# A change to a kernel

A Trainium2 kernel in raw Bass. Each change is traced through the code before it is run; then its result is given, and at the end why.

## The inputs

From the reference program:

~~~python
D_MODEL = 1024
BATCH = 1
SEQ = 256
DEPTH = 2
N_MEM = 256
N_MIXERS = 2
D_MIX = D_MODEL
ML_HEADS = 4
ML_HEAD_DIM = 192
ML_WIDTH = ML_HEADS * ML_HEAD_DIM
ML_CHUNK = 64
RG_WIDTH = 768
RG_BLOCKS = 8
RG_BLOCK_DIM = RG_WIDTH // RG_BLOCKS
RG_CONV = 4
RG_C = 8.0
XA_HEADS = 4
XA_HEAD_DIM = 64
XA_WIDTH = XA_HEADS * XA_HEAD_DIM
PEER_HEADS = 8
PEER_KEYS = 128
PEER_EXPERTS = PEER_KEYS * PEER_KEYS
PEER_HALF = 128
PEER_QDIM = 2 * PEER_HALF
PEER_TOPK = 16
PEER_TOK_BLOCK = 128
DN_ALPHA = (2 * DEPTH) ** 0.25
DN_BETA = (8 * DEPTH) ** -0.25
LN_EPS = 1e-5
N_A = (DEPTH + 1) // 2
N_B = DEPTH // 2
ML_IN = 4 * ML_WIDTH + 2 * ML_HEADS + XA_WIDTH
RG_IN = 2 * RG_WIDTH + XA_WIDTH
N_MIXERS_2 = 4
D_FF = 2816
EPS = 1e-6
S5_GROUP = 16
S5_GROUPS = D_MODEL // S5_GROUP
S5_STATE = 64
DT_MIN = 1e-3
DT_MAX = 1e-1
CONV_W = 31
GM_CHUNK = 128
GM_E = 2 * D_MODEL
GM_HEADS = 8
HEAD_DIM = 64
AT_HEADS = D_MODEL // HEAD_DIM
PATTERNS = ((128, 1), (512, 4), (2048, 16))
BLOCK = 128
def setup_inputs(seed=0):
    out = dict(first_inputs(seed))
    for name, value in second_inputs(seed + 1).items():
        if name != "x":
            out[name + "_2"] = value
    return out
def setup_inputs(seed=0):
    import zlib
    import numpy as np
    out = dict(_drawn_inputs(seed))
    spreads = {}
    factors = {'mlstm_norm_g': 8.0,
     'rglru_conv_b': 5.814,
     'rglru_b_a': 43.955,
     'rglru_b_x': 24.697,
     'peer_w_q': 5.595,
     'peer_subkeys': 5.583,
     'peer_u': 6.181,
     'peer_v': 5.592,
     's5_a_re_2': 200.0,
     's5_b_glu_2': 8.0,
     'cv_b_in_2': 8.0,
     'cv_dw_b_2': 5.117,
     'cv_ln_b_2': 8.0,
     'cv_b_out_2': 6.207,
     's5_a_im_2': 26.712,
     's5_log_dt_2': 28.576,
     's5_b_re_2': 37.168,
     's5_b_im_2': 36.848,
     's5_c_re_2': 37.264,
     's5_c_im_2': 37.32}
    for name, (base, spread) in spreads.items():
        noise = np.random.default_rng([zlib.crc32(name.encode()), seed]).standard_normal(out[name].shape)
        drawn = base * np.exp(spread * noise) if base else spread * noise
        out[name] = __import__('jax').numpy.asarray(drawn.astype(out[name].dtype))
    for name, factor in factors.items():
        out[name] = (out[name] * factor).astype(out[name].dtype)
    return out
~~~

## The kernel

This version passes the check below. Parts that the changes do not touch are left out, as marked.

~~~python
from contextlib import ExitStack
import numpy as np
import concourse.bass as bass
from concourse import mybir
ACT = mybir.ActivationFunctionType
ALU = mybir.AluOpType
AX = mybir.AxisListType.X
F32 = mybir.dt.float32
F32R = mybir.dt.float32r
U32 = mybir.dt.uint32
P = 128
S = 256
# ... lines 13 to 29 left out
PR_HEADS, PR_K = 8, 16
# ... lines 31 to 47 left out
class Steps:
    def __init__(self, who, found):
        self.who, self.found, self.n = who, found, 0
    def step(self, label=None):
        self.n += 1
        if label is not None:
            self.found[label] = (self.who, self.n)
        return 1
def weight_plan(A):
# ... lines 57 to 59 left out
    def rows(name, w, r0, k, p=P):
        plan.append((name, w[r0:r0 + k * p, :].rearrange("(k p) n -> p k n", p=p), p, k, w.shape[1]))
    def mix_out(i, p_main, k_main):
        w = A["w_out"][i]
        for c in range(k_main // 2):
            rows(f"wout{i}.{c}", w, 2 * c * p_main, 2, p_main)
        rows(f"wout{i}.x", w, k_main * p_main, 2)
# ... lines 67 to 72 left out
    def ffn(l, s):
# ... lines 74 to 76 left out
        for c in range(FF_T // 2):
            rows(f"w2.{l}{s}.{c}", A["ffn_w2_2"][l, s // 2], 256 * c, 2)
# ... lines 79 to 95 left out
    def outputs(t):
        for c in range(4):
            rows(f"wout1.{t}.{c}", A["w_out"][1], 256 * c, 2)
# ... lines 99 to 113 left out
    for l in range(DEPTH):
        ffn(l, 0)
        if l == 0:
# ... lines 117 to 120 left out
            for c in range(4):
                rows(f"s.out{c}", A["s5_w_out_2"][0], 256 * c, 2)
        else:
# ... lines 124 to 126 left out
            for c in range(4):
                rows(f"c.out{c}", A["cv_w_out_2"][0], 256 * c, 2)
# ... lines 129 to 131 left out
def slots_of(names, slots, start, fixed=()):
    at, last, fills = start, {}, {}
    place = {}
    for name in names:
# ... lines 136 to 139 left out
        else:
            if (name[:3] == "w1." or name in ("s.in0", "c.a0")) and at % 2:
                at += 1
            for first, slot in fixed:
                while name == first and at % slots != slot:
# ... lines 145 to 169 left out
def build(nc, A, out, known):
# ... lines 171 to 178 left out
    with ctx:
        base = {}
        def sb(name, shape, dt=F32):
            base[name] = -(-nc.sbuf_base // 32) * 32
            return ctx.enter_context(nc.sbuf_tensor(name, shape, dt))
        def over(name, which, at, *shape):
            return nc.alloc_sbuf_tensor_at(name, [P, *shape], F32R, offset=base[which] + 4 * at)
        names = (["pe_steps", "act_steps", "dve_steps", "pool_steps", "params", "tokens", "memory", "stored"]
                 + [f"weights{i}" for i in range(RING)] + [f"rows{i}" for i in range(ROWS)]
                 + [f"u_rows{i}" for i in range(U_SLOTS)] + [f"v_rows{i}" for i in range(V_SLOTS)]
                 + ["s5_b", "s5_c", "s5_c_im", "gate_blocks", "scores_home", "rows_home"])
        sems = {n: ctx.enter_context(nc.semaphore(n)) for n in names}
        pe_steps, act_steps, dve_steps, pool_steps, params, tokens, memory, stored, s5_b, s5_c, s5_c_im = (
            sems[n] for n in ("pe_steps", "act_steps", "dve_steps", "pool_steps", "params", "tokens", "memory", "stored", "s5_b", "s5_c", "s5_c_im"))
        def by(label):
            who, n = known[label] if known is not None else ("pe_steps", 1)
            return sems[who], n
        def count_of(label):
            return by(label)[1]
        def landed(name, label):
            n = found.get(("count", name), 0) + 16
            found[("count", name)] = n
            found[label] = (name, n)
# ... lines 202 to 219 left out
        ps = ctx.enter_context(nc.psum_tensor("ps", [P, BANKS, 512], F32))
# ... lines 221 to 235 left out
        TE = Steps("pe_steps", found)
        AC = Steps("act_steps", found)
        VE = Steps("dve_steps", found)
# ... lines 239 to 254 left out
        def chunk(name, e=None):
# ... lines 256 to 261 left out
            if e is not None:
                engine_of[e.who].wait_ge(sems[f"weights{slot}"], 16 * fill)
            return ring[0:p, slot, 0:k * n].rearrange("p (k n) -> p k n", k=k)
        def mm(o, l, r, first, last):
            return pe.matmul(o, l, r, start=first, stop=last)
# ... lines 267 to 273 left out
        def act_split(name):
# ... lines 275 to 278 left out
            act.wait_ge(sems[f"weights{slot}"], 16 * fill)
            act.copy(parts(name)[0], flat(name, ring, slot)).then_inc(act_steps, AC.step("hi " + name))
        def dve_split(name):
# ... lines 282 to 284 left out
            dve.wait_ge(sems[f"weights{slot}"], 16 * fill)
# ... lines 286 to 296 left out
        def mm3(o, left, right, first, last):
            mm(o, left[0], right[0], first, False)
            mm(o, left[0], right[1], False, False)
            return mm(o, left[1], right[0], False, last)
        def row(name, e):
# ... lines 302 to 305 left out
            engine_of[e.who].wait_ge(sems[f"rows{i % ROWS}"], 16 * (i // ROWS + 1))
# ... lines 307 to 435 left out
        def dve_ln_joined(t, rows):
            dve.tensor_tensor(x_tok[:, t, :], x_tok[:, t, :], rows, ALU.add).then_inc(dve_steps, VE.step())
        def dve_ln_sum(t, rows):
            dve.scalar_tensor_tensor(x_tok[:, t, :], x_tok[:, t, :], ALPHA, rows, ALU.mult, ALU.add).then_inc(dve_steps, VE.step())
# ... lines 440 to 445 left out
        def dve_ln_scaled(t, b, label):
            dve.scalar_tensor_tensor(x_tok[:, t, :], x_tok[:, t, :], ln_std[:, t:t + 1], row(b, VE), ALU.mult, ALU.add).then_inc(
                dve_steps, VE.step(label))
        def dve_mix_ln(i, t):
# ... lines 450 to 463 left out
            if (i, t) == (0, 0):
                for half in range(2):
                    v = x_tok[:, t, 512 * half:512 * half + 512]
                    dve.scalar_tensor_tensor(v, v, ln_std[:, t:t + 1], row(b, VE)[:, 512 * half:512 * half + 512], ALU.mult, ALU.add).then_inc(
                        dve_steps, VE.step(("x xp0.0 first", "x xp0.0")[half]))
# ... lines 469 to 472 left out
        def dve_peer_ln(i, t, part):
# ... lines 474 to 490 left out
            else:
# ... lines 492 to 499 left out
                if (i, t) == (DEPTH - 1, 0):
                    found["read value rows"] = found["acc peer1.0 read"]
# ... lines 502 to 505 left out
        def x_transposed(name, e, out_of, scale=None, func=None):
            for c in range(KD // 2):
# ... lines 508 to 511 left out
                if scale is None:
                    dst = out_of[:, 2 * c:2 * c + 2, :].rearrange("p a b -> p (a b)")
                    ins = act.copy(dst, o) if e is AC else dve.tensor_copy(dst, o)
                    ins.then_inc(sems[e.who], e.step(f"read {name}.{c}"))
                else:
                    for k in range(2):
# ... lines 518 to 522 left out
                        ins.then_inc(sems[e.who], e.step(f"read {name}.{c}"))
# ... lines 524 to 536 left out
        def sp_weights():
            for i, (name, src, p, k, n) in enumerate(chunks):
# ... lines 539 to 548 left out
                if name in HOMES:
                    home = "scores_home" if name == "wq0.4" else "rows_home"
                    for part in range(2):
                        nc.sync.dma_start(home_of(name)[:, part], src[:, 4 * part:4 * part + 4, :]).then_inc(sems[home], landed(home, f"chunk {name}"))
# ... lines 553 to 558 left out
                if name == "r.ai":
                    nc.sync.wait_ge(dve_steps, count_of("gate blocks cleared"))
                    for gate, w in enumerate((A["rglru_w_a"][0], A["rglru_w_x"][0])):
                        blocks = ring[:, slot, 896 * gate:896 * gate + 896].rearrange("p (a c) -> p a c", a=2)
                        for pair, pieces in ((blocks, GATE_PIECES), (gate_corners[:, 2 * gate:2 * gate + 2, :], GATE_CORNERS)):
                            for b, r0, r1, c0, c1, row_at, col_at in pieces:
                                nc.sync.dma_start(pair[row_at:row_at + r1 - r0, :, col_at:col_at + c1 - c0],
                                                  w[b::4, r0:r1, c0:c1].rearrange("g i j -> i g j")).then_inc(
                                    sems["gate_blocks"], landed("gate_blocks", "gate blocks loaded"))
                    continue
                nc.sync.dma_start(ring[0:p, slot, 0:k * n].rearrange("p (k n) -> p k n", k=k), src).then_inc(sems[f"weights{slot}"], landed(f"weights{slot}", f"chunk {name}"))
# ... lines 570 to 690 left out
        def act_m_split(c):
# ... lines 692 to 694 left out
            act.wait_ge(sems[f"weights{slot}"], 16 * fill)
            act.copy(m_hi_slots[M_SLOT[c]], flat(f"m.{c}", ring, slot)).then_inc(act_steps, AC.step(f"hi m.{c}"))
        def dve_m_split(c):
            slot, fill, _ = ring_at[f"m.{c}"]
            dve.wait_ge(act_steps, count_of(f"hi m.{c}"))
            dve.wait_ge(sems[f"weights{slot}"], 16 * fill)
# ... lines 701 to 1027 left out
        def pe_head_in_halves():
# ... lines 1029 to 1034 left out
            def half_scores(half):
                pe.wait_ge(act_steps, count_of(f"read first pq{half}"))
                o = open_tile(f"first ps{half}")
                mm(o[:, 0:P], qT[:, 0, half, tokens_of(0)], skT[:, half, :], True, True).then_inc(pe_steps, TE.step(f"tile first ps{half}"))
            query(open_tile("first pq0"), 0, range(KD)).then_inc(pe_steps, TE.step("tile first pq0"))
            o = open_tile("first pq1")
            query(o, 1, range(5))
            half_scores(0)
            query(o, 1, range(5, KD)).then_inc(pe_steps, TE.step("tile first pq1"))
# ... lines 1044 to 1119 left out
        def pe_row_spread(J, k):
            for name, i in rows_at.items():
                if SPREAD_AT.get(i) == J and k in (12, 13):
                    if k == 12:
                        pe.wait_ge(sems[f"rows{i % ROWS}"], 16 * (i // ROWS + 1))
# ... lines 1125 to 1133 left out
        def pe_peers():
# ... lines 1135 to 1140 left out
            for J in range(STEPS):
# ... lines 1142 to 1144 left out
                for k in range(PR_K):
# ... lines 1146 to 1151 left out
                    if J == STEPS - 1 and k == 0:
                        use_banks(0, 1, 2, 3)
                        last_in[0] = last_in[1] = "value rows"
# ... lines 1155 to 1159 left out
                    pe.wait_ge(sems[f"v_rows{g % V_SLOTS}"], 16 * (g // V_SLOTS + 1))
# ... lines 1161 to 1166 left out
        def coef_part(J, k):
            if 0 < J < STEPS - 1:
                return slice(0, PR_K), ""
            return (slice(0, 8), " first") if k < 8 else (slice(8, PR_K), "")
# ... lines 1171 to 1196 left out
        def act_peers():
# ... lines 1198 to 1206 left out
            for t in range(TT):
# ... lines 1208 to 1214 left out
                if t == 0:
                    for half, kind in ((0, "pq"), (0, "ps"), (1, "pq"), (1, "ps")):
                        o = tile_of(AC, f"first {kind}{half}")
                        dst = qT[:, 0, half, tokens_of(0)] if kind == "pq" else sc[:, 0, P * half:P * half + P]
                        act.copy(dst, o[:, 0:P]).then_inc(act_steps, AC.step(f"read first {kind}{half}"))
# ... lines 1220 to 1281 left out
        def dve_numbers(J, picks, label):
# ... lines 1283 to 1301 left out
            dve.scalar_tensor_tensor(ix[J % 4][:, picks].bitcast(U32), ids[:, 0, picks], float(PR_KEYS), ids[:, 1, picks], ALU.mult, ALU.add).then_inc(
                dve_steps, VE.step(label))
            dve.wait_ge(dve_steps, VE.n)
        def dve_select(J):
# ... lines 1306 to 1313 left out
            for p in range(2):
                if J == 0:
                    dve.wait_ge(act_steps, count_of(f"read first ps{p}"))
# ... lines 1317 to 1324 left out
            if J == 0:
                flat_cand, first, second = cand.rearrange("p a b -> p (a b)"), slice(0, 8), slice(8, PR_K)
                dve_top8(fv[b], fi[b].bitcast(U32), flat_cand, first)
                dve_numbers(J, first, "ix 0 first")
                dve.match_replace(flat_cand, fv[b][:, first], flat_cand, NEG).then_inc(dve_steps, VE.step())
# ... lines 1330 to 1366 left out
        def dve_dots(J, k0, k1):
# ... lines 1368 to 1373 left out
            for k in range(k0, k1):
                g = PR_K * J + k
                dve.wait_ge(sems[f"u_rows{g % U_SLOTS}"], 16 * (g // U_SLOTS + 1))
# ... lines 1377 to 1392 left out
        def dve_value_rows():
            J = STEPS - 1
            dve.wait_ge(act_steps, count_of("x scaled"))
            for k in range(DVE_FROM, PR_K):
                g = PR_K * J + k
                dve.wait_ge(sems[f"v_rows{g % V_SLOTS}"], 16 * (g // V_SLOTS + 1))
# ... lines 1399 to 1473 left out
        def pool_peers():
            def gather(J, k, ring_, sem_, slots, used, table):
# ... lines 1476 to 1478 left out
                pool.indirect_dma_start(ring_[:, g % slots, :], None, table,
                                                  bass.IndirectOffsetOnAxis(ix[J % 4][:, k:k + 1].bitcast(U32), 0),
                                                  element_offset=0).then_inc(sems[f"{sem_}{g % slots}"], landed(f"{sem_}{g % slots}", f"{sem_} {g}"))
            def values(J, k):
# ... lines 1483 to 1489 left out
                if J == STEPS - 1:
                    first = PR_K * (J - 1)
                    if k < 4:
                        return [first + k]
                    return [first + 2 * k - 4, first + 2 * k - 3] if k < 12 else [first + k + 8]
                return [at] if k >= 8 else []
            for J in range(STEPS + 1):
# ... lines 1497 to 1506 left out
                for k in range(PR_K):
                    if J == 0 and k in (0, 8):
                        pool.wait_ge(dve_steps, count_of("ix 0" if k else "ix 0 first"))
# ... lines 1510 to 1558 left out
        def pe_gate_pair(t, pair):
            if t == 0 and pair == 0:
                pe.wait_ge(sems["gate_blocks"], count_of("gate blocks loaded"))
# ... lines 1562 to 1582 left out
        def pe_tile_scores(t, side):
# ... lines 1584 to 1586 left out
            rows = slice(64 * side, 64 * side + 64)
            for pair in range(2):
                i = mm(o[:, 256 * pair:256 * pair + 256], xq_of(t)[rows, pair, :], k_mem[rows, 1, pair, :], True, True)
# ... lines 1590 to 1807 left out
        def pe_tokens(n, t, warm=0):
            first = None
            if warm:
                first = open_tile(f"{n}t.{t}.0")
                keep_active(first, warm)
# ... lines 1813 to 1815 left out
            else:
                pe.wait_ge(dve_steps, count_of(f"x {n}.{t}" if (n, t) != ("xp0", 0) else "x xp0.0 first"))
                src = lambda k: x_tile(t, k)
            for half in range(2):
                if half and (n, t) == ("xp0", 0):
                    pe.wait_ge(dve_steps, count_of("x xp0.0"))
                o = first if warm and half == 0 else open_tile(f"{n}t.{t}.{half}")
# ... lines 1823 to 1881 left out
        def dve_boundary(n, nxt, src, tmp, ready, first=None):
            for t in range(TT):
                if first is not None:
                    first(t)
# ... lines 1886 to 1962 left out
        def act_ffn(l, s, nxt, after=()):
# ... lines 1964 to 1990 left out
        def dve_ffn(l, s, nxt, after=()):
# ... lines 1992 to 2071 left out
        S5_L = 4
        S5_C = S // S5_L
# ... lines 2074 to 2085 left out
        bbk = area(16384, S5_L, 2, S5_J, 16)
        cpu = area(20480, S5_L + 1, 2, S5_J, 16)
# ... lines 2088 to 2125 left out
        def pe_s5():
# ... lines 2127 to 2131 left out
            release("s.in1")
            def rows_c(part):
                pe.wait_ge((s5_c, s5_c_im)[part], count_of(f"s5 c{part} loaded"))
                for m in range(0, KD, 4):
                    if part and m:
                        pe.wait_ge(act_steps, count_of("read s.c00"))
                    o = c_turned(part, m)
                    for q in range(4):
                        i = pe.transpose(o[:, 128 * q:128 * q + 128], c_raw[:, part, m + q, :], ident[:, :])
                    i.then_inc(pe_steps, TE.step(f"tile s.c{part}{m}"))
            def rows_b(g):
                pe.wait_ge(act_steps, count_of(f"bbz {g}"))
                for part in range(2):
                    o = open_tile(f"s.b{part}.{g}")
                    for q in range(4):
                        i = pe.transpose(o[:, 128 * q:128 * q + 128], bbz[:, g % 2, part, q, :], ident[:, :])
                    i.then_inc(pe_steps, TE.step(f"tile s.b{part}.{g}"))
            def lags(g):
                pe.wait_ge(pool_steps, count_of(f"cp {g}"))
                o = open_tile(f"s.k{g}")
                for q in range(4):
                    for part in range(2):
                        i = mm(o[0:32, 128 * q:128 * q + 128], bbz[:, g % 2, part, q, 96:128], cp[g % 3][:, part, q, 0:128], part == 0, part == 1)
                i.then_inc(pe_steps, TE.step(f"tile s.k{g}"))
            def drive(g):
                o = open_tile(f"s.v{g}")
                if g == 0:
                    keep_active(o, 20)
                pe.wait_ge(act_steps, count_of(f"wb {g}"))
                if g % 2 == 0:
                    pe.wait_ge(*by(f"read s.u{g // 2}"))
                for part in range(2):
                    for q in range(4):
                        i = mm(o[:, 256 * part + 64 * q:256 * part + 64 * q + 64], wb[:, g % 2, part, q, :], u4[:, 4 * g + q, :], True, True)
                i.then_inc(pe_steps, TE.step(f"tile s.v{g}"))
            def outputs(g):
                pe.wait_ge(act_steps, count_of(f"read s.k{g}"))
                pe.wait_ge(pool_steps, count_of(f"state {g}"))
                for q in range(4):
                    at = 256 * (g % 2) + 64 * q
                    o = acc[:, g // 2, at:at + 64]
                    mm(o, tm[:, g % 2, q, :], u4[:, 4 * g + q, :], True, False)
                    for part in range(2):
                        i = mm(o[:, 1:64], cp[g % 3][:, part, q, 32:160], w_st[:, g % 2, part, q, 0:63], False, part == 1)
                i.then_inc(pe_steps, TE.step(f"s.y {g}"))
            pe.wait_ge(dve_steps, count_of("acc ffn00 read"))
            rows_c(0)
            for c in range(2, 4):
                if c < 3:
                    rows_c(c - 1)
                else:
                    rows_b(0)
                w = chunk(f"s.in{c}", TE)
                pe_columns(f"s.u{c}", w, x_fm)
                release(f"s.in{c}")
            for g in range(S5_G):
                drive(g)
                if g + 1 < S5_G:
                    rows_b(g + 1)
                lags(g)
                if g:
                    outputs(g - 1)
            glu = [open_tile("s.g0")]
            keep_active(glu[0], 22)
            outputs(S5_G - 1)
            def glu_half(c, half, ks):
                w = chunk(f"s.glu{c}", TE)
                for k in ks:
                    if c == 0 and half == 0 and k % 4 == 0:
                        pe.wait_ge(dve_steps, count_of(f"y dve {k // 4}"))
                        pe.wait_ge(act_steps, count_of(f"y act {k // 4}"))
                    i = mm(glu[c][:, 256 * half:256 * half + 256], w[:, k, half * P:half * P + P], y_fm[:, k, :], k == 0, k == KD - 1)
                return i
            for c in range(4):
                if c:
                    glu.append(open_tile(f"s.g{c}"))
                glu_half(c, 0, range(4))
            for c in range(4):
                glu_half(c, 0, range(4, KD))
                glu_half(c, 1, range(KD)).then_inc(pe_steps, TE.step(f"tile s.g{c}"))
# ... lines 2212 to 2225 stand in the diff
            return dst, src
        def dve_s5_skip(g):
            o = tile_of(VE, f"s.k{g}")[0:32, :].rearrange("p (q n) -> p q n", q=4)[:, :, 0:32]
            dve.tensor_tensor(o, o, d_eye[0:32, 4 * g:4 * g + 4, :], ALU.add).then_inc(dve_steps, VE.step(f"skip {g}"))
        def act_s5_lags(g):
            act.wait_ge(dve_steps, count_of(f"skip {g}"))
            o = tile_of(AC, f"s.k{g}")[0:32, :].rearrange("p (q n) -> p q n", q=4)
            if g >= 2:
                act.wait_ge(pe_steps, count_of(f"s.y {g - 2}"))
            for m in range(S5_L):
                act.copy(tm[32 * m:32 * m + 32, g % 2, :, 32 * m:P], o[:, :, 0:P - 32 * m]).then_inc(act_steps, AC.step(f"read s.k{g}"))
        def act_s5_bbz(g):
            if g >= 2:
                act.wait_ge(pe_steps, count_of(f"tile s.k{g - 2}"))
            for part in range(2):
                for two in range(2):
                    r = slice(64 * two, 64 * two + 64)
                    dst = bbz[r, g % 2, part, :, :].rearrange("p q (m two h) -> p two q m h", m=S5_L, two=2)[:, two, :, :, :]
                    act.copy(dst, bbk[r, :, part, 4 * g:4 * g + 4, :].rearrange("p m j h -> p j m h")).then_inc(act_steps, AC.step(f"bbz {g}"))
        def act_s5_wb(g):
            if g >= 2:
                act.wait_ge(pe_steps, count_of(f"tile s.v{g - 2}"))
            for part in range(2):
                o = tile_of(AC, f"s.b{part}.{g}")
                act.copy(wb[:, g % 2, part, :, :].rearrange("p a b -> p (a b)"), o).then_inc(act_steps, AC.step(f"read s.b{part}.{g}"))
            found[f"wb {g}"] = (AC.who, AC.n)
        def act_s5_whole(g):
            act.wait_ge(pool_steps, count_of(f"ang {g}"))
            act.activation(whole, ang[g % 2], ACT.Copy, bias=ROUND).then_inc(act_steps, AC.step())
            act.wait_ge(act_steps, AC.n)
            act.activation(whole, whole, ACT.Copy, bias=-ROUND).then_inc(act_steps, AC.step(f"whole {g}"))
        def act_s5_cs(g):
            act.wait_ge(pool_steps, count_of(f"turn {g}"))
            if g >= 2:
                act.wait_ge(dve_steps, count_of(f"s.q {g - 2}"))
            b = g % 2
            act.activation(cs[:, b, 1, :, :], ang[b], ACT.Sin, scale=TWO_PI / 2).then_inc(act_steps, AC.step())
            act.wait_ge(act_steps, AC.n)
            act.activation(cs[:, b, 1, :, :], cs[:, b, 1, :, :], ACT.Square).then_inc(act_steps, AC.step())
            act.wait_ge(act_steps, AC.n)
            act.activation(cs[:, b, 0, :, :], cs[:, b, 1, :, :], ACT.Copy, scale=-2.0, bias=1.0).then_inc(act_steps, AC.step())
            act.wait_ge(act_steps, AC.n)
            act.activation(cs[:, b, 1, :, :], ang[b], ACT.Sin, scale=TWO_PI).then_inc(act_steps, AC.step(f"cs {g}"))
        def act_s5_params():
            act.wait_ge(dve_steps, count_of("log dt"))
            act.activation(s5v(V_DT), col_s5[:, 64:96], ACT.Exp).then_inc(act_steps, AC.step("dt"))
            act.wait_ge(dve_steps, count_of("dt re"))
            act.activation(s5v(V_MAG), s5v(V_MAG), ACT.Exp).then_inc(act_steps, AC.step("mag"))
            act.wait_ge(dve_steps, count_of("angle"))
            act.activation(s5v(V_SIN), s5v(V_ANG), ACT.Sin, scale=TWO_PI).then_inc(act_steps, AC.step())
            act.activation(s5v(V_COS), s5v(V_ANG), ACT.Sin, scale=TWO_PI / 2).then_inc(act_steps, AC.step("sines"))
        def act_s5():
            n = "mid01"
            def c_copies(part):
                for m in range(0, KD, 4):
                    act.wait_ge(pe_steps, count_of(f"tile s.c{part}{m}"))
                    o = c_turned(part, m).rearrange("p (j two h) -> p two j h", two=2, h=16)
                    for two in range(2):
                        r = slice(64 * two, 64 * two + 64)
                        act.activation(cpu[r, 0, part, 4 * m:4 * m + 16, :], o[r, two, :, :], ACT.Copy,
                                       scale=-1.0 if part else 1.0).then_inc(act_steps, AC.step(f"read s.c{part}{m}"))
            act_s5_whole(0)
            act_s5_cs(0)
            u4_rows(AC, 0)
            c_copies(0)
            act_s5_whole(1)
            c_copies(1)
            found["cpu 0"] = (AC.who, AC.n)
            act.wait_ge(dve_steps, count_of("b powers"))
            act.wait_ge(pool_steps, count_of("s5 cleared"))
            act_s5_bbz(0)
            u4_rows(AC, 1)
            act_s5_cs(1)
# ... lines 2299 to 2304 stand in the diff
                    act.activation(y_lo[half][:, 8 * (b % 2):8 * (b % 2) + 8, :], acc[:, b, :].rearrange("p (j c) -> p j c", c=S5_C),
                                   ACT.Gelu_apprx_tanh).then_inc(act_steps, AC.step(f"y gelu {b}"))
            def rows_y(half, qs):
                act.wait_ge(act_steps, AC.n)
                act.wait_ge(pe_steps, count_of("s.y 5"))
                for q in qs:
                    for l in range(S5_L):
                        dst, src = y_rows(l, q, half)
                        act.copy(dst, src).then_inc(act_steps, AC.step(f"y act {half}"))
            for g in range(S5_G):
                if g + 1 < S5_G:
                    act_s5_wb(g + 1)
                if g + 2 < S5_G:
                    act_s5_bbz(g + 2)
                if 0 < g < S5_G - 1:
                    act_s5_cs(g + 1)
                act_s5_lags(g)
                if g + 2 < S5_G:
                    act_s5_whole(g + 2)
                if g == S5_G - 2:
                    act.activation(spare, spare, ACT.Gelu_apprx_tanh).then_inc(act_steps, AC.step())
                    gelus(0)
                    rows_y(0, (2,))
            rows_y(0, (3,))
            gelus(1)
            rows_y(1, (3,))
            act.wait_ge(act_steps, AC.n)
            act.wait_ge(pool_steps, count_of(f"cp {S5_G - 1}"))
            act_split("s.out0")
            act_split("s.out1")
            for c in range(4):
                o = tile_of(AC, f"s.g{c}")
                for k in range(2):
                    m = 2 * c + k
                    act.activation(sgm[:, m, :], o[:, S * k:S * k + S], ACT.Sigmoid, bias=col[:, COL_GLU + m:COL_GLU + m + 1]).then_inc(act_steps, AC.step(f"read s.g{c}"))
                if c in (1, 2):
                    act_split(f"s.out{c + 1}")
            for name in ffn_chunks(0, 2)[:2]:
                act_split(name)
            act_boundary(n, "ffn02", acc_half, 1.0, acc_ready(n), area(4096, D))
        def pool_s5_cp(g):
            if g >= 3:
                pool.wait_ge(pe_steps, count_of(f"s.y {g - 3}"))
            for two in range(2):
                pool.wait_ge(pool_steps, PO.n)
                for part in range(2):
                    r = slice(64 * two, 64 * two + 64)
                    dst = cp[g % 3][r, part, :, :].rearrange("p q (l two h) -> p two q l h", l=S5_L + 1, two=2)[:, two, :, :, :]
                    pool.tensor_copy(dst, cpu[r, :, part, 4 * g:4 * g + 4, :].rearrange("p l j h -> p j l h")).then_inc(pool_steps, PO.step(f"cp {g}"))
            pool.wait_ge(pool_steps, PO.n)
        def pool_s5_ang(g):
            if g >= 2:
                pool.wait_ge(act_steps, count_of(f"cs {g - 2}"))
            pool.tensor_tensor(ang[g % 2], s5v(V_ANG4)[:, 4 * g:4 * g + 4].unsqueeze(2).to_broadcast([P, 4, S5_C]),
                               t_row[:, 0:S5_C].unsqueeze(1).to_broadcast([P, 4, S5_C]), ALU.mult).then_inc(pool_steps, PO.step(f"ang {g}"))
        def pool_s5_turn(g):
            pool.wait_ge(act_steps, count_of(f"whole {g}"))
            pool.tensor_tensor(ang[g % 2], ang[g % 2], whole, ALU.subtract).then_inc(pool_steps, PO.step(f"turn {g}"))
        def pool_s5():
            pool_s5_loads()
            pool.wait_ge(dve_steps, count_of("angle4"))
            pool_s5_ang(0)
            pool_s5_turn(0)
            pool_s5_ang(1)
            pool.memset(bbz, 0.0).then_inc(pool_steps, PO.step())
            pool.memset(tm, 0.0).then_inc(pool_steps, PO.step("s5 cleared"))
            pool.memset(cp_first, 0.0).then_inc(pool_steps, PO.step())
            pool_s5_turn(1)
            pool.wait_ge(act_steps, count_of("cpu 0"))
            pool.wait_ge(dve_steps, count_of("s5 powers"))
            c_power(pool, PO, 4, p_tmp1, p_tmp2)
            pool.wait_ge(dve_steps, count_of("c powers"))
            pool_s5_cp(0)
            pool.wait_ge(pe_steps, count_of("tile s.u3"))
            pool.memset(cp_third, 0.0).then_inc(pool_steps, PO.step())
            for g in range(S5_G + 1):
                b = g % 2
                if g:
                    if g >= 3:
                        pool.wait_ge(pe_steps, count_of(f"s.y {g - 3}"))
# ... lines 2385 to 2404 left out
        def c_power(eng, E, k, t1, t2):
            states = near_states if E is VE else of_states
            eng.tensor_tensor(t1, cpu[:, 0, :, :, :], states(V_AR[k]), ALU.mult).then_inc(sems[E.who], E.step())
            eng.tensor_tensor(t2, cpu[:, 0, :, :, :], states(V_AI[k]), ALU.mult).then_inc(sems[E.who], E.step())
            eng.wait_ge(sems[E.who], E.n)
            eng.tensor_tensor(cpu[:, k, 0, :, :], t1[:, 0, :, :], t2[:, 1, :, :], ALU.add).then_inc(sems[E.who], E.step())
            eng.tensor_tensor(cpu[:, k, 1, :, :], t1[:, 1, :, :], t2[:, 0, :, :], ALU.subtract).then_inc(sems[E.who], E.step())
            eng.wait_ge(sems[E.who], E.n)
# ... lines 2413 to 2419 left out
        def dve_s5_params():
            re, im = col_s5[:, 0:32], col_s5[:, 32:64]
            V = s5v
            def two(out, a, b, op):
                dve.tensor_tensor(V(out), a, b, op).then_inc(dve_steps, VE.step())
            def done():
                dve.wait_ge(dve_steps, VE.n)
            dve.tensor_copy(V(V_TMP), col_s5[:, 64:96]).then_inc(dve_steps, VE.step("log dt"))
            two(V_DEN, re, re, ALU.mult)
            two(V_TMP2, im, im, ALU.mult)
            done()
            two(V_DEN, V(V_DEN), V(V_TMP2), ALU.add)
            done()
            dve.reciprocal(V(V_DEN), V(V_DEN)).then_inc(dve_steps, VE.step())
            dve.wait_ge(act_steps, count_of("dt"))
            dve.tensor_tensor(V(V_MAG), V(V_DT), re, ALU.mult).then_inc(dve_steps, VE.step("dt re"))
            two(V_ANG, V(V_DT), im, ALU.mult)
            done()
            dve.tensor_scalar(V(V_ANG), V(V_ANG), 1.0 / (2.0 * np.pi), None, ALU.mult).then_inc(dve_steps, VE.step())
            done()
            dve.tensor_scalar(V(V_TMP), V(V_ANG), ROUND, None, ALU.add).then_inc(dve_steps, VE.step())
            done()
            dve.tensor_scalar(V(V_TMP), V(V_TMP), ROUND, None, ALU.subtract).then_inc(dve_steps, VE.step())
            done()
            dve.tensor_tensor(V(V_ANG), V(V_ANG), V(V_TMP), ALU.subtract).then_inc(dve_steps, VE.step("angle"))
            done()
            dve.tensor_scalar(V(V_ANG4), V(V_ANG), float(S5_L), None, ALU.mult).then_inc(dve_steps, VE.step())
            done()
            dve.tensor_scalar(V(V_TMP3), V(V_ANG4), ROUND, None, ALU.add).then_inc(dve_steps, VE.step())
            done()
            dve.tensor_scalar(V(V_TMP3), V(V_TMP3), ROUND, None, ALU.subtract).then_inc(dve_steps, VE.step())
            done()
            dve.tensor_tensor(V(V_ANG4), V(V_ANG4), V(V_TMP3), ALU.subtract).then_inc(dve_steps, VE.step("angle4"))
            dve.tensor_tensor(d_eye[0:32, :, :], ident[0:32, 0:32].unsqueeze(1).to_broadcast([32, 32, 32]),
                              col_s5[0:32, 96:128].unsqueeze(2).to_broadcast([32, 32, 32]), ALU.mult).then_inc(dve_steps, VE.step("d eye"))
            dve.wait_ge(act_steps, count_of("sines"))
            dve.wait_ge(act_steps, count_of("mag"))
            two(V_MAG4, V(V_MAG), V(V_MAG), ALU.mult)
            two(V_COS, V(V_COS), V(V_COS), ALU.mult)
            done()
            dve.tensor_scalar(V(V_COS), V(V_COS), -2.0, 1.0, ALU.mult, ALU.add).then_inc(dve_steps, VE.step())
            two(V_AI[1], V(V_SIN), V(V_MAG), ALU.mult)
            two(V_MAG4, V(V_MAG4), V(V_MAG4), ALU.mult)
            done()
            two(V_AR[1], V(V_COS), V(V_MAG), ALU.mult)
            done()
            dve.tensor_scalar(V(V_COS), V(V_AR[1]), 1.0, None, ALU.subtract).then_inc(dve_steps, VE.step())
            two(V_TMP, V(V_AI[1]), im, ALU.mult)
            two(V_TMP2, V(V_AI[1]), re, ALU.mult)
            done()
            two(V_FR, V(V_COS), re, ALU.mult)
            two(V_FI, V(V_COS), im, ALU.mult)
            done()
            two(V_FR, V(V_FR), V(V_TMP), ALU.add)
            two(V_FI, V(V_TMP2), V(V_FI), ALU.subtract)
            done()
            two(V_FR, V(V_FR), V(V_DEN), ALU.mult)
            two(V_FI, V(V_FI), V(V_DEN), ALU.mult)
            for k, (i, j) in ((2, (1, 1)), (3, (2, 1)), (4, (2, 2))):
                two(V_TMP, V(V_AI[i]), V(V_AI[j]), ALU.mult)
                two(V_TMP2, V(V_AR[i]), V(V_AI[j]), ALU.mult)
                two(V_AR[k], V(V_AR[i]), V(V_AR[j]), ALU.mult)
                two(V_AI[k], V(V_AI[i]), V(V_AR[j]), ALU.mult)
                done()
                two(V_AR[k], V(V_AR[k]), V(V_TMP), ALU.subtract)
                two(V_AI[k], V(V_AI[k]), V(V_TMP2), ALU.add)
                done()
            found["s5 powers"] = (VE.who, VE.n)
        def dve_near_powers():
            dve.wait_ge(dve_steps, count_of("acc ffn00 read"))
            dve.tensor_copy(acc[:, 3, 0:288], skT[:, :, :].rearrange("p a b -> p (a b)")[:, 224:512]).then_inc(dve_steps, VE.step())
            dve.wait_ge(dve_steps, VE.n)
        def dve_s5():
            n = "mid01"
            dve_near_powers()
            dve.wait_ge(s5_b, count_of("s5 b loaded"))
            dve_times(bbk[:, 3, 0, :, :], bbk[:, 3, 1, :, :], b_raw, V_FR, V_FI)
            for k in range(1, S5_L):
                dve_times(bbk[:, 3 - k, 0, :, :], bbk[:, 3 - k, 1, :, :], bbk[:, 3, :, :, :], V_AR[k], V_AI[k])
                found["b powers"] = (VE.who, VE.n)
            dve.wait_ge(act_steps, count_of("cpu 0"))
# ... lines 2501 to 2507 stand in the diff
                    v = cs[:, 1 - b, :, :, :]
                    dve.wait_ge(dve_steps, count_of(f"scan {g - 1}"))
                    if g >= 3:
                        dve.wait_ge(pool_steps, count_of(f"state {g - 3}"))
                    dve.tensor_tensor(w_q1[:, 1 - b, :, :, :], w_sc[:, 1 - b, :, :, :], v, ALU.mult).then_inc(dve_steps, VE.step())
                    dve.tensor_tensor(w_q2[:, 1 - b, :, :, :], w_sc[:, 1 - b, :, :, :], swapped(v), ALU.mult).then_inc(dve_steps, VE.step(f"s.q {g - 1}"))
                if g < S5_G:
                    dve.wait_ge(act_steps, count_of(f"cs {g}"))
                    v = cs[:, b, :, :, :]
                    o = tile_of(VE, f"s.v{g}").rearrange("p (a q c) -> p a q c", a=2, q=4)
                    if g >= 2:
                        dve.wait_ge(pool_steps, count_of(f"in im {g - 2}"))
                    dve.tensor_tensor(w_t1[:, b, :, :, :], o, v, ALU.mult).then_inc(dve_steps, VE.step(f"t1 {g}"))
                    dve.tensor_tensor(w_t2[:, b, :, :, :], o, swapped(v), ALU.mult).then_inc(dve_steps, VE.step(f"read s.v{g}"))
                    for part in range(2):
                        dve.wait_ge(pool_steps, count_of(f"in {('re', 'im')[part]} {g}"))
                        for q in range(4):
                            dve.tensor_tensor_scan(w_sc[:, b, part, q, :], s5v(V_MAG4)[:, 4 * g + q:4 * g + q + 1].to_broadcast([P, S5_C]),
                                                   w_in[:, b, part, q, :], 0.0, ALU.mult, ALU.add).then_inc(dve_steps, VE.step(f"scan {g}"))
                    dve_s5_skip(g)
            dve.wait_ge(act_steps, count_of("y gelu 1"))
            dve.wait_ge(pe_steps, count_of("s.y 5"))
            for q in range(S5_L - Y_ACT[0]):
                for l in range(S5_L):
                    dst, src = y_rows(l, q, 0)
                    dve.tensor_copy(dst, src).then_inc(dve_steps, VE.step("y dve 0"))
            dve.wait_ge(act_steps, count_of("y gelu 3"))
            for q in range(S5_L - Y_ACT[1]):
                for l in range(S5_L):
                    dst, src = y_rows(l, q, 1)
                    dve.tensor_copy(dst, src).then_inc(dve_steps, VE.step("y dve 1"))
            dve.wait_ge(dve_steps, VE.n)
            dve.wait_ge(act_steps, count_of("y act 1"))
            dve_split("s.out0")
            dve_split("s.out1")
            dve.wait_ge(pe_steps, count_of(f"s.y {S5_G - 1}"))
            for c in range(4):
                dve.wait_ge(act_steps, count_of(f"read s.g{c}"))
                v = slice(2 * c, 2 * c + 2)
                dve.tensor_tensor(z_hi[:, v, :], sgm[:, v, :], y_fm[:, v, :], ALU.mult).then_inc(dve_steps, VE.step())
                dve.tensor_tensor(sgm[:, v, :], sgm[:, v, :], y_fm[:, v, :], ALU.mult).then_inc(dve_steps, VE.step())
                dve.wait_ge(dve_steps, VE.n)
                dve.tensor_tensor(z_lo[:, v, :], sgm[:, v, :], z_hi[:, v, :].bitcast(F32), ALU.subtract).then_inc(dve_steps, VE.step(f"s.z{c}"))
                if c in (1, 2):
                    dve_split(f"s.out{c + 1}")
            for name in ffn_chunks(0, 2)[:2]:
                dve_split(name)
            dve_boundary(n, "ffn02", acc_half, tmp_s5, acc_ready(n))
        tmp_s5 = area(11264, TT, D)
        CP = CV_TAPS - 1
        z_pad = area(2048, KD, S + CP)
        c_acc = area(4352, KD, S)
        c_sg = area(6400, 2, S)
        c_sq = area(6912, KD, S)
        c_mean, c_rstd = area(8960, S), area(9216, S)
        ones_d = area(9472, P)
        tmp_c = area(9600, TT, D)
        c_odd = area(11648, S)
        c_diag = area(11904, 15, P)
        c_prod = area(13824, 8, S)
        c_odd_pool = c_odd
        c_sums = acc[:, 1, :].rearrange("p (a b) -> p a b", a=2)
        PE_TAP, SHARED, POOL_TAPS, DVE_TAPS = 6, 7, (1, 3), (0, 2, 4, 5)
        POOL_SHARE = 18
        MEAN_ORDER = POOL_TAPS + DVE_TAPS + (PE_TAP, SHARED)
        POOL_WORK = [(f, CV_TAPS) for f in POOL_TAPS] + [(SHARED, POOL_SHARE)]
        GATED_AT = {0: {16: 1, 22: 2}, 2: {16: 3, 22: 4}, 4: {16: 5, 22: 6}, 5: {8: 7}}
        def c_tile(t):
            return c_acc[:, :, tokens_of(t)]
        def pe_conv():
            n = "mid11"
            for c in range(4):
                wa, wg = chunk(f"c.a{c}", TE), chunk(f"c.g{c}", TE)
                if c == 0:
                    pe_token_halves(n, "c.0", lambda half: (wa, wg)[half][:, :, 0:P], warm=18)
                for f in range(2):
                    if c == 0 and f == 0:
                        continue
                    o = open_tile(f"c.{2 * c + f}")
                    for half, w in ((0, wa), (1, wg)):
# ... lines 2588 to 2644 left out
        def act_conv():
# ... lines 2646 to 2649 left out
            for f in range(KD):
# ... lines 2651 to 2654 left out
                for n_f, g in enumerate(POOL_TAPS):
                    if 3 * n_f < f <= 3 * n_f + 3:
                        first = f - 3 * n_f - 1
                        act_products(n_f, g, (0, 8, 18)[first], (8, 18, CV_TAPS)[first])
# ... lines 2659 to 2761 left out
        def pool_row_starts(a, b):
            plan = row_plan(A)
            for i in range(a, b):
# ... lines 2765 to 2767 left out
                pool.dma_start(rowb[0:1, i % ROWS, :], src.rearrange("(a n) -> a n", a=1)).then_inc(
                    sems[f"rows{i % ROWS}"], landed(f"rows{i % ROWS}", f"row loaded {name}"))
        def pool_rows(a, b):
            plan = row_plan(A)
            for i in range(a, b):
# ... lines 2773 to 2776 left out
                pool.dma_start(rowb[:, i % ROWS, 0:w], src.partition_broadcast(P)).then_inc(sems[f"rows{i % ROWS}"], landed(f"rows{i % ROWS}", f"row loaded {name}"))
# ... lines 2778 to 2878 left out
~~~

## The check

Each version is built for the chip and then run in the instruction-level simulator with its race detector on. The run must end, and the outputs must be finite and agree with the reference within bounds. A version can fail by a data race, a semaphore race, a deadlock, NaN or inf, wrong values, a read of memory that it has not written, or a refusal by the build. The simulator fills memory that was never written with NaN and refuses most reads of bytes that still belong to an earlier tile. The race detector takes semaphore waits and drains, with what follows from them, as order. Queue order serves between TensorE's matmuls and transposes, except in the row-tile case below; on another engine it does not order a compute instruction's write after an earlier compute instruction's read, whatever the distance. It also counts as data races, when nothing orders them, two engines on one PSUM bank and 32-partition quadrant, reads included; two matmuls from different row tiles of one tiling mode into one bank and quadrant; and two Pool instructions in which different Q7 cores both read or both write the same 16 partitions, the cores being counted from each operand's start partition. A wait on an engine's compute instruction covers its earlier compute instructions. Most reads of SBUF or PSUM bytes last written under another tensor's name are refused, padding included.

## Change 1, to the kernel above

~~~diff
--- before.py
+++ after.py
@@ -2212,14 +2212,14 @@
                 release(f"s.glu{c}")
             pe_out(n, [f"s.out{c}" for c in range(4)], None, "ffn02",
                    lambda k: pe.wait_ge(dve_steps, count_of(f"s.z{k // 2}")), lhs_split=(z_hi, z_lo))
-        def u4_rows(e, c):
+        def u4_rows(e, c, ms=range(S5_L), label=None):
             o = tile_of(e, f"s.u{c}")
-            for m in range(S5_L):
+            for m in ms:
                 for q in range(4):
                     dst = u4[32 * m:32 * m + 32, 8 * c + q:8 * c + 8:4, :]
                     src = o[32 * q:32 * q + 32, :].rearrange("p (a c m) -> p m a c", a=2, m=S5_L)[:, m, :, :]
                     ins = act.copy(dst, src) if e is AC else dve.tensor_copy(dst, src)
-                    ins.then_inc(sems[e.who], e.step(f"read s.u{c}"))
+                    ins.then_inc(sems[e.who], e.step(label or f"read s.u{c}"))
         def y_rows(l, q, half):
             dst = y_fm[32 * q:32 * q + 32, 4 * half:4 * half + 4, l::S5_L]
             src = y_lo[half][32 * l:32 * l + 32, q::4, :]
@@ -2299,6 +2299,8 @@
             act_s5_wb(0)
             u4_rows(AC, 2)
             act_s5_bbz(1)
+            act.wait_ge(dve_steps, count_of("first rows of s.u3"))
+            u4_rows(AC, 3, (2, 3))
             def gelus(half):
                 for b in (2 * half, 2 * half + 1):
                     act.wait_ge(pe_steps, count_of(f"s.y {2 * b + 1}"))
@@ -2501,7 +2503,7 @@
             for k in (1, 2, 3):
                 c_power(dve, VE, k, d_tmp1, d_tmp2)
             found["c powers"] = (VE.who, VE.n)
-            u4_rows(VE, 3)
+            u4_rows(VE, 3, (0, 1), "first rows of s.u3")
             for g in range(S5_G + 1):
                 b = g % 2
                 if g:
~~~

### Trace

1. The diff, hunk by hunk.
 - `u4_rows` gains `ms` and `label`. It touches the PSUM tile `s.u{c}`, the buffer `u4`, and the label given to each step.
 - `act_s5`: after `act_s5_bbz(1)` come a wait on `dve_steps` and `u4_rows(AC, 3, (2, 3))`.
 - `dve_s5`: `u4_rows(VE, 3)` becomes `u4_rows(VE, 3, (0, 1), "first rows of s.u3")`.

2. Coverage. For c=3, DVE does m=0,1 with q=0..3: 8 copies into `u4[0:32]` and `u4[32:64]`, columns 24+q and 28+q. ACT does m=2,3: 8 copies into partitions 64:96 and 96:128, same columns. The old loop made 16 copies and the union is the same 16. For c=0,1,2 the default `range(S5_L)` is m=0..3, and `label or f"read s.u{c}"` falls back to the old name. No element is lost or written twice.

3. Labels. `found[label]` keeps the last step. "first rows of s.u3" is DVE's 8th copy. "read s.u3" is now only produced by ACT, at its 8th copy. Does a reader expect it on `dve_steps`? The printed reader is `pe.wait_ge(*by(f"read s.u{g // 2}"))` for g=6, and `by` returns both semaphore and number, so it becomes an `act_steps` wait. s.u0 to s.u2 already come from ACT through the same line. The body of `open_tile` is left out; its tiles are read by either engine (`s.v` by DVE, `s.b` by ACT), and no printed line ties this label to `dve_steps`.

4. Does PE see DVE's half before reading u4 in `drive(6)`? PE waits for ACT's last copy; ACT issued it after `act.wait_ge(dve_steps, count_of("first rows of s.u3"))`. A wait covers the earlier instructions, so the chain runs DVE copy 8, ACT copy 8, PE matmul. `outputs(6)` and `drive(7)` follow on PE. Closed by that new wait.

5. PSUM bank of s.u3. DVE and ACT would both read one bank, and the Trainium skill's PSUM page counts reads against reads as a collision. ACT's first read follows DVE's eighth. DVE then moves to `tile_of(VE, "s.v0")`. Could s.v0 share the bank? PE would have to have refilled it after "read s.u3", which is ACT's last copy, so ACT would be finished. The refill itself is likewise ordered after both engines.

6. Deadlock: what does the new ACT wait need? DVE must pass "s5 b loaded", act "cpu 0", three `c_power` calls and the tile s.u3. "cpu 0" is set after `c_copies(1)`, earlier in `act_s5`. PE must reach s.u3: `rows_c(0)`, `rows_c(1)`, s.u2, then `rows_b(0)` needing "bbz 0", which ACT issues before `u4_rows(AC, 1)`. Tiles s.b0.0, s.b1.0 and s.u2 are read by ACT before the new wait. PE's s.u3 comes before `drive(0)`, so it needs neither "wb 0" nor "cp 0". DVE's copies stand before its loop, so they need no "cs 1", "in re 0" or "s.k0".

7. Onward progress. If a later tile such as s.k0 takes the bank of s.u3, it waits for ACT's copies. Those wait for DVE's first rows and for the tile s.u3, which step 6 shows to be independent of s.k0. `rows_b(1)` needs "bbz 1", issued before the new wait. Pool's `pool_s5_cp(0)` needs "c powers", and DVE reaches that before its copies; Pool's next wait is on "tile s.u3", which PE produces. No cycle appears.

8. Memory under u4's last columns. The address of u4 is left out. Might DVE's `d_tmp1`/`d_tmp2` or earlier data lie there? The new wait covers all DVE work before it, the `c_power` reads included, and `tile_of` is the gate on PE as for ACT's other row groups. Pool temporaries: the old DVE writer had no Pool wait between "cpu 0" and its copies, so ACT has no weaker order: it holds everything DVE had at that point.

9. Other ACT neighbours. `act_s5_bbz(1)` writes `bbz`; the next loop starts with `act_s5_wb(1)` on `wb`. Neither reads the new u4 rows. Operand legality: ACT reads PSUM partitions 32q and writes SBUF partitions 64 and 96, 32 rows each; the Trainium skill's PSUM page lets ScalarE read PSUM, and `u4_rows(AC, 2)` makes the same shapes.

10. Later DVE ordering that used its own "read s.u3": PE's `outputs(6)` and `outputs(7)` write `acc[:, 3]`, which DVE read as near states. PE's `drive(6)` wait reaches DVE's copies through ACT, and those copies come after `c_power`'s own completion waits. Closed.

11. Weighing: no fault was found. The riskiest access is ACT's read of the s.u3 bank beside DVE's, closed by the wait on "first rows of s.u3"; PE's reuse rides on the same chain. The residual risk is a left-out line that pairs `dve_steps` with "read s.u3". The forecast is that the version passes.

Verdict before the run: it passes the check (chance of passing: 93 in 100).

### Result

The version passed the check. It also gave the right result on a Trainium2 chip.

## Why change 1 passed

A near version failed with a data race:

~~~text
PsumBankConflict: PSUM bank conflict (core 0): Activation READ(ps) and the earlier DVE READ(ps) both use PSUM bank 1, partitions 0-31, and nothing orders them: the earlier instruction is DVE instruction #2450 and engine Activation is only synchronized with DVE instructions through #2433.
Prior Instruction I-16681 : DVE TensorCopy out=[dt.float32@mix_fm_set+83456:[[2560, 32], [256, 2], [1, 64]]] in=[dt.float32@ps_set+513:[[2048, 32], [4, 128]]]  update:S[dve_steps]++1
Current Instruction I-11339 : ACT TensorCopy wait:S[pe_steps]>=757 out=[dt.float32@mix_fm_set+165376:[[2560, 32], [256, 2], [1, 64]]] in=[dt.float32@ps_set+514:[[2048, 32], [4, 128]]]  update:S[act_steps]++1
~~~

From that version to this one:

~~~diff
--- before.py
+++ after.py
@@ -2299,8 +2299,7 @@
             act_s5_wb(0)
             u4_rows(AC, 2)
-            u4_rows(AC, 3, (2,))
             act_s5_bbz(1)
             act.wait_ge(dve_steps, count_of("first rows of s.u3"))
-            u4_rows(AC, 3, (3,))
+            u4_rows(AC, 3, (2, 3))
             def gelus(half):
                 for b in (2 * half, 2 * half + 1):
~~~

The change splits one PSUM tile, `s.u3`, between two reading engines. Each `q` loop reads all four 32-partition quadrants of the same bank, so splitting by `m` separates neither banks nor quadrants.

The deciding rule comes from the message and the PSUM skill page: two engines on one bank and quadrant collide, reads included. `act.wait_ge(dve_steps, count_of("first rows of s.u3"))` stands before both ACT groups. Its count is DVE's eighth copy, so the two engines' reads never overlap.

The near version put `u4_rows(AC, 3, (2,))` above that wait. Its message pairs DVE reading `ps_set+513` (m=1, q=0, the fifth of the eight copies) with ACT reading `ps_set+514` (m=2, q=0), both in bank 1, partitions 0-31. ACT held only `S[pe_steps]>=757` and DVE through #2433, short of #2450. The two destinations were disjoint; only the shared bank failed.

PE is covered too: `drive(6)` waits through `by("read s.u3")`, now ACT's last copy, which itself follows DVE's eight. In the kernel before the change DVE alone read this tile. The accepted version also ran correctly on the chip; the near version on a chip is not run.

The trace in hindsight. The forecast was right. Step 5 decided it: it names the bank hazard, reads included, and the order that closes it, "ACT's first read follows DVE's eighth"; step 11 names the wait. Step 4 correctly carried the same wait on to PE. The counts hold: 8 DVE copies and 8 ACT copies make the former 16, on columns 24+q and 28+q.

Step 3 and the refill half of step 5 rested on the left-out body of `open_tile`, step 8 on the unseen address of `u4`, and step 10 on the unseen `near_states`. The pass settles these for the checker. It also settles step 6's deadlock question.

To carry over. When the reads of one PSUM tile are divided between two engines and share a bank and quadrant, check that every read of the second engine there stands behind a wait that covers the first engine's last read there, because disjoint columns and disjoint destinations do not separate a bank and quadrant.
